# A change to a kernel

A Trainium2 kernel in raw Bass. Each change is traced through the code before it is run; then its result is given, and at the end why.

## The inputs

From the reference program:

~~~python
D_MODEL = 1024
BATCH = 1
SEQ = 256
DEPTH = 2
GRID_W = 64
CTX_LEN = 256
EPS = 1e-6
FOURIER_HEADS = 4
FOURIER_HEAD_DIM = D_MODEL // 8
FOURIER_WIDTH = FOURIER_HEADS * FOURIER_HEAD_DIM
HEAD_DIM = 64
N_Q_HEADS = (D_MODEL // 2) // HEAD_DIM
N_KV_HEADS = 2
GQA_GROUP = N_Q_HEADS // N_KV_HEADS
ATTN_WIDTH = N_Q_HEADS * HEAD_DIM
KV_WIDTH = N_KV_HEADS * HEAD_DIM
Q_END = FOURIER_WIDTH + ATTN_WIDTH
IN_WIDTH = Q_END + 2 * KV_WIDTH
MIX_WIDTH = FOURIER_WIDTH + ATTN_WIDTH
WINDOW = 128
BLOCK = 128
ROPE_THETA = 10000.0
POOL_WINDOWS = (2, 4, 8, 16)
POOL_GROUP = D_MODEL // len(POOL_WINDOWS)
FFN_HIDDEN = ((-(-8 * D_MODEL // 3)) + 255) // 256 * 256
N_EVEN = (DEPTH + 1) // 2
N_ODD = DEPTH // 2
DEPTH_2 = 1
DN_HEADS = 8
DN_HEAD_DIM = 128
DN_W = DN_HEADS * DN_HEAD_DIM
DN_CONV = 4
DN_CHUNK = 64
NSA_HEADS = 16
NSA_GROUPS = 4
NSA_REP = NSA_HEADS // NSA_GROUPS
NSA_HEAD_DIM = 64
NSA_W = NSA_HEADS * NSA_HEAD_DIM
NSA_KV_W = NSA_GROUPS * NSA_HEAD_DIM
NEG = -1e30
def setup_inputs(seed=0):
    out = dict(first_inputs(seed))
    for name, value in second_inputs(seed + 1).items():
        if name != "x":
            out[name + "_2"] = value
    return out
def setup_inputs(seed=0):
    import zlib
    import numpy as np
    out = dict(_drawn_inputs(seed))
    spreads = {}
    factors = {'ctx': 2.927,
     'norm_mix_g': 3.026,
     'attn_sink': 64.0,
     'norm_mix_2': 4.391,
     'dn_out_norm_2': 8.0,
     'nsa_q_norm_2': 8.0,
     'nsa_k_norm_cmp_2': 200.0,
     'nsa_k_norm_slc_2': 92.262,
     'nsa_k_norm_win_2': 34.4,
     'cmp_pos_k_2': 8.0,
     'cmp_pos_v_2': 29.736,
     'norm_mlp_2': 12.586}
    for name, (base, spread) in spreads.items():
        noise = np.random.default_rng([zlib.crc32(name.encode()), seed]).standard_normal(out[name].shape)
        drawn = base * np.exp(spread * noise) if base else spread * noise
        out[name] = __import__('jax').numpy.asarray(drawn.astype(out[name].dtype))
    for name, factor in factors.items():
        out[name] = (out[name] * factor).astype(out[name].dtype)
    return out
~~~

## The kernel

This version passes the check below. Parts that the changes do not touch are left out, as marked.

~~~python
from contextlib import ExitStack
import numpy as np
import concourse.bass as bass
from concourse import mybir
F32 = mybir.dt.float32
F32R = mybir.dt.float32r
ALU = mybir.AluOpType
ACT = mybir.ActivationFunctionType
AX = mybir.AxisListType.X
D = 1024
T = 256
KT = 8
EPS = 1e-6
# ... lines 14 to 25 left out
def weight_plan():
    p = []
    def add(name, n, size=SLOT, split=True, first=0):
        p.extend((name, first + i, size, split) for i in range(n))
# ... lines 30 to 40 left out
    for layer in range(2):
# ... lines 42 to 44 left out
        for j in range(22):
            add(f"w13_{layer}", 1, first=j)
            if ADA_UP[layer](j):
                of, i = next(rows)
                add(f"adaT{of}", 1, split=False, first=i)
        for j in range(11):
            add(f"w2_{layer}", 1, first=j)
            if ADA_DOWN[layer](j):
                of, i = next(rows)
                add(f"adaT{of}", 1, split=False, first=i)
        if layer == 0:
# ... lines 56 to 66 stand in the diff
    add("gn", 8)
    add("gd", 8)
    add("wout2", 4)
    extra.append((len(p) + NSLOT, len(p) + 32, NEXTRA))
    add("up", 16)
    add("down", 16)
    return p, extra
COLS = {}
_at = 0
for _name, _n in [("c", 16), ("ab0", 48), ("ab1", 48), ("nm", 16), ("nf", 16), ("ps", 8), ("fg", 8),
# ... lines 77 to 96 left out
class Mark:
# ... lines 98 to 101 left out
    def up(self, *steps):
        self.n += 1
        for s in steps:
            assert self.value.setdefault(s, self.n) == self.n, s
        return self.sem, 1
    def note(self, step):
        assert self.value.setdefault(step, self.n) == self.n, step
    def now(self):
        return self.sem, self.n
    def at(self, *step):
        step = step[0] if len(step) == 1 else step
        return self.sem, self.value[step] if self.counted else 0
# ... lines 114 to 116 left out
    def wait_ge(self, sem, value):
        if self.seen.get(id(sem), 0) < value:
            self.seen[id(sem)] = value
            self.eng.wait_ge(sem, value)
# ... lines 121 to 129 left out
    def take(self, *until):
        i = self.n % self.count
        self.n += 1
        before, self.until[i] = self.until[i], until
        return i, before
class Flow:
# ... lines 136 to 160 left out
    def used(self, c):
# ... lines 162 to 175 left out
    def take(self, name, ahead=AHEAD):
        n = self.unit
        c, o, size = UNITS[n]
        assert PLAN[c][0] == name, (name, PLAN[c])
        if o == 0:
            assert c == self.chunk, (name, c, self.chunk)
            self.chunk += 1
        self.unit += 1
        new = self.split_to(n)
        for k in range(n + 1, min(n + ahead + 1, len(UNITS))):
            if k >= self.split:
                if self.uheld[k % NUNIT] or not self.may_load(UNITS[k][0]):
                    break
                new += self.split_to(k)
        self.fetch()
        return n, new
    def done(self, n):
        self.uheld[n % NUNIT] = False
# ... lines 194 to 196 left out
PLAN, EXTRA = weight_plan()
NS = NSLOT + NEXTRA
def slots_of_plan():
    slot_of, earlier = [], []
    last = [-1] * NS
# ... lines 202 to 206 left out
        last[m] = c
# ... lines 208 to 224 left out
NORMS = ("mix0", "ctx", "ffn0", "mix1", "ffn1", "fin", "mix2", "mlp2")
# ... lines 226 to 229 left out
def program(nc, a):
    ctx = ExitStack()
    with ctx:
        area = [ctx]
        def sb(name, shape, dt=F32):
            return area[-1].enter_context(nc.sbuf_tensor("sb_" + name, shape, dt))
        def gap(n, size):
            sb(f"gap{n}", [128, size // 4])
        def sem(name):
            return ctx.enter_context(nc.semaphore(name))
# ... lines 240 to 243 left out
        bank = [ctx.enter_context(nc.psum_tensor(f"bank{i}", [128, 512], F32)) for i in range(8)]
        RG, RO, RA = (0, 1, 2), (3, 7), (4, 5, 6)
        RGS, RAS = (0, 1), (2, 4, 5, 6)
        pe, act, dve, pool = Mark(sem("s_pe")), Mark(sem("s_act")), Mark(sem("s_dve")), Mark(sem("s_pool"))
        hi_done, lo_dve = Mark(sem("s_hi")), Mark(sem("s_lo_dve"))
        s_slot = [sem(f"s_slot{i}") for i in range(NS)]
        s_col, s_con0, s_x, s_c, s_ctx, s_con1, s_con2 = [sem(f"s_in{i}") for i in range(7)]
# ... lines 251 to 257 left out
        xh = sb("xh", [128, KT, T], F32R)
        xl = sb("xl", [128, KT, T], F32R)
        sq = sb("sq", [128, KT, T])
        tmp = sb("tmp", [128, 6, T])
        dev = sb("dev", [128, 8, 2])
        mods = sb("mods", [128, 2, 48])
        cmod = sb("cmod", [128, 16])
        scl = sb("scl", [128, 8, 8])
# ... lines 266 to 301 left out
        z8 = sb("z8", [128, 8, T])
# ... lines 303 to 311 left out
        gt = sb("gt", [128, 2, 64])
        beta = sb("beta", [128, 2, 8])
        gg = sb("gg", [128, 2, 8])
        ea = sb("ea", [128, 8])
        gate = sb("gate", [128, 2, 48])
        gw = sb("gw", [128, 2, 2, 8])
        qg = sb("qg", [128, 8])
# ... lines 319 to 367 left out
        def K(name, lo=0, hi=None):
            i, s, e = CON[name]
            return con[i][:, s + lo:(e if hi is None else s + hi)]
        def C(name, lo=0, hi=None):
            s, e = COLS[name]
            return col[:, s + lo:(e if hi is None else s + hi)]
        def columns(ap, n=128):
            return ap.to_broadcast([128, n])
        def flat(ap):
            return ap.rearrange("p a t -> p (a t)")
# ... lines 378 to 384 left out
        def unit_of(n):
            c, o, size = UNITS[n]
            return chunk(c)[:, o:o + size], whi[:, n % NUNIT, 0:size], wlo[:, n % NUNIT, 0:size]
        def lo_done(n):
            return lo_dve.at(n)
        ones, ident = K("ones"), K("ident")
# ... lines 391 to 411 left out
        def ps_of(step):
            return bank[bank_of.get(step, 0)]
        def ta_of(step):
            return tmp[:, act_tmp.get(step, 0), :]
        def tv_of(step):
            return tmp[:, 3 + dve_tmp.get(step, 0), :]
        def tensor_program(te):
            P, F = Waiter(te), Flow()
            turn, until_of = {}, {}
            def take(of, step, *until):
                b = of[turn.get(of, 0) % len(of)]
                turn[of] = turn.get(of, 0) + 1
                for mark, s in until_of.get(b, ()):
                    P.wait_ge(*mark.at(s))
                until_of[b] = until
                bank_of[step] = b
                return bank[b]
            def mm3(out, wh, wl, rh, rl, start, stop, skip=False):
                te.matmul(out, wh, rh, start=start, stop=False, skip_group_check=skip)
                te.matmul(out, wh, rl, start=False, stop=False, skip_group_check=skip)
                return te.matmul(out, wl, rh, start=False, stop=stop, skip_group_check=skip)
            def product(n, rh, rl, ready, out):
                _, hi, lo = unit_of(n)
                P.wait_ge(*lo_done(n))
# ... lines 436 to 445 left out
            def mean_square(norm, k):
                if k == 0:
                    for t in range(2):
                        take(RA, ("ms", norm, t), (act, ("sd", norm)))
                P.wait_ge(*act.at("sq", norm, k))
                for t in range(2):
                    end = te.matmul(ps_of(("ms", norm, t))[:, t:t + 1], sq[:, k, t * 128:(t + 1) * 128], ones[:, 0:1], start=k == 0, stop=k == KT - 1)
                if k == KT - 1:
                    end.then_inc(*pe.up(("ms", norm)))
            idles = iter(range(100))
            def idle(n):
                for _ in range(n):
                    ps = take(RA, ("idle", next(idles)))
                    te.matmul(ps[:, 0:T], ident, con[0][:, 0:T], start=True, stop=True)
            def mean_square_rest(norm):
                ps = take(RA, ("ms", norm, 0), (act, ("sd", norm)))
                bank_of[("ms", norm, 1)] = bank_of[("ms", norm, 0)]
                P.wait_ge(*pool.at("sum", norm, KT - 2))
                for t in range(2):
                    te.matmul(ps[:, t:t + 1], sq[:, 0, t * 128:(t + 1) * 128], ones[:, 0:1], start=t == 0, stop=False, skip_group_check=True)
                idle(2)
                P.wait_ge(*act.at("sq", norm, KT - 1))
# ... lines 468 to 481 stand in the diff
                    te.transpose(ps[:, t * 128:(t + 1) * 128], ident, ident)
            def opening(name, norm, outs, steps):
                us = [F.take(name)[0] for _ in outs]
                for u in us:
                    P.wait_ge(*lo_done(u))
                for k in range(KT):
                    c = slice(k * 128, (k + 1) * 128)
                    P.wait_ge(*act.at("xh", norm, k))
                    for u, (out, clear) in zip(us, outs):
                        _, hi, lo = unit_of(u)
# ... lines 492 to 494 left out
                    for u, (out, _), step in zip(us, outs, steps):
                        _, hi, _ = unit_of(u)
                        end = te.matmul(out, hi[:, c], xl[:, k, :], start=False, stop=k == KT - 1, skip_group_check=True)
                        if k == KT - 1:
                            end.then_inc(*pe.up(step, ("unit", u)))
# ... lines 500 to 559 left out
            _, hi, lo = unit_of(u)
# ... lines 561 to 632 left out
            for j in range(8):
                u, _ = F.take("mixout")
                ps = take(RG, ("mo", j), (dve, ("h", "ffn0", j)))
                product(u, ah, al, "a", ps[:, 0:T]).then_inc(*pe.up(("mo", j), ("unit", u)))
# ... lines 637 to 639 left out
            def swiglu(layer, norm, after):
# ... lines 641 to 645 left out
                for j in range(NH0):
# ... lines 647 to 649 left out
                    for e in range(2 if j else 0):
                        u, _ = F.take(f"w13_{layer}")
                        product(u, xh, xl, norm, ps[:, e * T:(e + 1) * T]).then_inc(*pe.up(("up", layer, j, e), ("unit", u)))
# ... lines 653 to 656 left out
                for j in range(8):
                    ps = take(RG, ("down", layer, j), (dve, ("h", after, j)))
                    for k in range(NH0):
                        if n % 8 == 0:
                            u, _ = F.take(f"w2_{layer}")
                            _, hi, lo = unit_of(u)
                            P.wait_ge(*lo_done(u))
                        P.wait_ge(*dve.at("hid", layer, k))
                        c = slice((n % 8) * 128, (n % 8 + 1) * 128)
                        end = mm3(ps[:, 0:T], hi[:, c], lo[:, c], hh[:, k, :], hl[:, k, :], k == 0, k == NH0 - 1)
                        steps = [("unit", u)] * (n % 8 == 7) + [("down", layer, j)] * (k == NH0 - 1)
                        if steps:
                            end.then_inc(*pe.up(*steps))
                        if n % 8 == 7:
                            F.done(u)
# ... lines 672 to 680 stand in the diff
                    u, _ = F.take("poolw", 1)
                    _, hi, lo = unit_of(u)
                    P.wait_ge(*lo_done(u))
                for t in range(2):
                    ps = take(RG, ("z", g, t), (act, ("z", g, t)))
                    q = slice(t * 128, (t + 1) * 128)
                    for c in range(2):
                        P.wait_ge(*dve.at("mix1", 2 * g + c))
                        o = (g % 2) * 512 + c * T
                        end = mm3(ps[:, 0:T], xh[:, 2 * g + c, q], xl[:, 2 * g + c, q], hi[:, o:o + T], lo[:, o:o + T], c == 0, c == 1)
                    end.then_inc(*pe.up(("z", g, t), ("unit", u)) if g % 2 and t else pe.up(("z", g, t)))
# ... lines 692 to 697 left out
            for j in range(8):
                ps = take(RG, ("pool", j), (dve, ("h", "ffn1", j)))
                for t in range(2):
                    P.wait_ge(*act.at("z", j // 2, t))
                    o = (j // 2 * 2 + t) * T
                    end = te.matmul(ps[:, 0:T], z8[:, j // 2 * 2 + t, (j % 2) * 128:(j % 2 + 1) * 128], w[:, o:o + T], start=t == 0, stop=t == 1)
                end.then_inc(*pe.up(("pool", j)))
            F.used(c_pool)
            pe.note("poolm")
            mean_square_rest("ffn1")
# ... lines 708 to 728 stand in the diff
                for e in range(2):
                    P.wait_ge(*act.at("f1sq", j - 1 + e))
                    end = column_sums(lambda t: hs[:, t, 2 * e:2 * e + 2], sq[:, (j - 1 + e) % 4, :], 0, heads2)
                end.then_inc(*pe.up(("hs", j)))
            def f1_spread(j):
                ps = take(RA, ("hb", j), (dve, ("nq", j)))
# ... lines 735 to 742 left out
            def f1(j):
                u, _ = F.take("f1")
                ps = take(RG, ("f1", j), (act, ("f1", j)))
                product(u, xh, xl, "mix2", ps[:, 0:T]).then_inc(*pe.up(("f1", j), ("unit", u)))
                if j == 6:
                    compressed2(0)
                if j < 12 and j % 2 == 0 and j > 0:
                    f1_squares(j - 1)
                if j < 12 and j % 2 and j > 1:
                    f1_spread(j - 2)
            def hidden(e):
                ps = take(RO, ("hidden", e), (act, ("hidden", e)))
                P.wait_ge(*dve.at("blocks", e))
                for half in range(2):
# ... lines 757 to 763 left out
                    end.then_inc(*pe.up(("cw1", 2 * e + half)))
# ... lines 765 to 839 left out
            def values2(e):
                two = [take(RG, ("vsw", e, t), (act, ("vsw", e, t))) for t in range(2)]
                for k in range(KT):
                    if k % 4 == 0:
                        u, _ = F.take("tm1")
                        _, hi, lo = unit_of(u)
                        P.wait_ge(*lo_done(u))
                    c = slice((k % 4) * T, (k % 4 + 1) * T)
                    for t in range(2):
                        q = slice(t * 128, (t + 1) * 128)
                        end = mm3(two[t][:, 0:T], xh[:, k, q], xl[:, k, q], hi[:, c], lo[:, c], k == 0, k == KT - 1)
# ... lines 851 to 857 stand in the diff
            compressed(0)
            for j in (5, 6, 7):
                f1(j)
            hidden(1)
            f1(8)
            compressed(1)
# ... lines 864 to 1023 left out
            for p2 in range(4):
# ... lines 1025 to 1032 left out
                if p2 == 0:
                    sums = take(RO, "odss", (dve, "odvar"))[:, 0:16].rearrange("p (t n) -> p t n", t=2)
# ... lines 1035 to 1068 left out
            for j in range(8):
                ps = take(RG, ("mdown", j), (dve, ("out", j)))
                for k in range(NH2):
                    if n % 8 == 0:
                        u, _ = F.take("down")
                        _, hi, lo = unit_of(u)
# ... lines 1075 to 1083 left out
        def scalar_program(sc):
            A, F = Waiter(sc), Flow()
            temps = Turns(3)
            def temp(step, *until):
                i, before = temps.take(*until)
                for mark, s in before:
                    A.wait_ge(*mark.at(s))
                act_tmp[step] = i
                return tmp[:, i, :]
            def split(units):
                for n in units:
                    x, hi, _ = unit_of(n)
# ... lines 1096 to 1099 left out
            def weights(name, ahead=AHEAD):
                n, new = F.take(name, ahead)
                split(new)
                F.done(n)
            def square(norm, k, src, landed_, free):
                if k == 0:
                    A.wait_ge(s_con0, 16)
                    sc.activation(warm[:, :], ones[:, 0:1], ACT.Sqrt).then_inc(*act.up())
                    if free:
                        A.wait_ge(*pe.at(free))
                A.wait_ge(*landed_)
                sc.activation(sq[:, k, :], src[:, k, :], ACT.Square).then_inc(*act.up(("sq", norm, k)))
            def deviation(norm):
                d = dev[:, NORMS.index(norm), :]
                A.wait_ge(*pe.at("ms", norm))
                if norm in ("mix0", "ctx", "mix2"):
                    for t in range(2):
                        sc.activation(d[:, t:t + 1], ps_of(("ms", norm, t))[:, t:t + 1], ACT.Sqrt, bias=C("eps"), scale=1.0 / D).then_inc(*act.up(*[("sd", norm)] * t))
                else:
                    sc.activation(d, ps_of(("ms", norm, 0))[:, 0:2], ACT.Sqrt, bias=C("eps"), scale=1.0 / D).then_inc(*act.up(("sd", norm)))
# ... lines 1120 to 1177 left out
            for i in range(N0 + 3):
# ... lines 1179 to 1203 left out
                if 0 <= i - 3 < N0:
                    j, t = PAIRS0[i - 3]
                    if t == 1:
                        A.wait_ge(*pe.at("pv", i - 3))
                        sc.activation(ah[:, 4 + j, :], ps_of(("o", j))[:, 0:T], ACT.Copy).then_inc(*act.up(("ah", 4 + j)))
# ... lines 1209 to 1214 left out
            def swiglu(layer, norm, after, free):
# ... lines 1216 to 1222 left out
                def store(j):
# ... lines 1224 to 1227 left out
                    sc.activation(hh[:, j, :], ta_of(("silu", layer, j)), ACT.Copy).then_inc(*act.up(("hh", layer, j)))
                for j in range(NH0):
# ... lines 1230 to 1232 left out
                    sc.activation(temp(("silu", layer, j), (dve, ("hid", layer, j))), ps_of(("up", layer, j))[:, 0:T], ACT.Silu).then_inc(*act.up(("silu", layer, j)))
# ... lines 1234 to 1238 left out
                n = 0
                for j in range(8):
                    for k in range(NH0):
                        if n % 8 == 0:
                            weights(f"w2_{layer}")
                        if n % 16 == 15 and ADA_DOWN[layer](n // 16):
# ... lines 1245 to 1250 stand in the diff
            for g in range(4):
                if g % 2 == 0:
                    weights("poolw", 1)
                for t in range(2):
                    A.wait_ge(*pe.at("z", g, t))
                    sc.activation(z8[:, 2 * g + t, :], ps_of(("z", g, t))[:, 0:T], ACT.Copy).then_inc(*act.up(("z", g, t)))
            c = F.raw("poolm")
            for j in range(8):
                square("ffn1", j, h, dve.at("h", "ffn1", j), ("ms", "mix1"))
# ... lines 1260 to 1284 stand in the diff
                    A.wait_ge(*pe.at("hb", j - 4))
                sc.activation(flat(hdev[:, j // 2 % 2, :, :]), ps_of(("hs", j))[:, 0:8], ACT.Sqrt, bias=C("eps"), scale=1.0 / 64).then_inc(*act.up(("hsd", j)))
            def f1(j):
                weights("f1")
                if j == 6:
                    compressed2()
                if j < 12 and j % 2 == 0 and j > 0:
                    f1_deviation(j - 1)
                A.wait_ge(*pe.at("f1", j))
                ps = ps_of(("f1", j))[:, 0:T]
                if j >= 12:
                    sc.activation(kcv[:, j - 12, :], ps, ACT.Copy).then_inc(*act.up(("f1", j)))
                    return
                if j < 4:
                    A.wait_ge(*pe.at("ms", "mix2"))
                else:
                    A.wait_ge(*pe.at("hs", (j - 4) // 2 * 2 + 1))
                sc.activation(sq[:, j % 4, :], ps, ACT.Square).then_inc(*act.up(("f1sq", j)))
                dst = nq[:, j, :] if j < 8 else ksw[:, j - 8, :]
                sc.activation(dst, ps, ACT.Copy).then_inc(*act.up(("f1", j)))
            def hidden(e):
                for half in range(2):
                    F.used(F.raw("cw1"))
                A.wait_ge(*pe.at("cw1", 2 * e + 1))
                if e:
                    A.wait_ge(*pe.at("hidT", 0))
                sc.activation(hrow[:, :], ps_of(("hidden", e))[:, 0:128], ACT.Copy).then_inc(*act.up(("hidden", e)))
            def compressed(e):
                A.wait_ge(*dve.at("cubic", e))
                sc.activation(hx[:, 1, :], hx[:, 1, :], ACT.Tanh, scale=float(np.sqrt(2.0 / np.pi))).then_inc(*act.up(("gelu", e)))
            def compressed2():
                A.wait_ge(*pe.at("kcmp"))
                sc.activation(hx[:, 2, :], ps_of("kcmp")[:, 0:60], ACT.Square).then_inc(*act.up("kcsq"))
                A.wait_ge(*dve.at("kcvar"))
                sc.activation(hx[:, 0, :], hx[:, 2, :], ACT.Sqrt).then_inc(*act.up("kcsd"))
            def cmp_scores(t):
                A.wait_ge(*dve.at("cmax", t))
                pv = pcs[:, t, :, 0:15]
                sc.activation(pv, pv, ACT.Exp).then_inc(*act.up(("cexp", t)))
            def cmp_turn(t):
                A.wait_ge(*pe.at("ptc", t))
                sc.activation(ptc[:, :, t, :], ps_of(("ptc", t))[:, :].rearrange("p (g q) -> p g q", g=4), ACT.Copy).then_inc(*act.up(("ptc", t)))
            def attn_head(i):
                if i < N2:
# ... lines 1329 to 1331 left out
                    for u in range(2):
                        for t, (lo, hi) in enumerate(CUTS):
                            p = ss[:, i % 3, u, lo:hi]
                            sc.activation(p, p, ACT.Exp, bias=x[:, 1, u, t:t + 1], scale=slope((2 * aa + u) * 4 + r), accum_out=x[:, 2, u, t:t + 1]).then_inc(*act.up(("nsexp", i, u, t)))
            def attn_tail(i):
                if 0 <= i - 2 < N2:
                    if i - 2 >= 2:
                        A.wait_ge(*pe.at("npv", i - 4))
                    for u in range(2):
                        A.wait_ge(*pe.at("npt", i - 2, u))
                        sc.activation(pt2[:, i % 2, u, :], ps_of(("npt", i - 2, u))[:, 0:384], ACT.Copy).then_inc(*act.up(("npt", i - 2, u)))
                if 0 <= i - 3 < N2:
                    aa, r, e = PAIRS2[i - 3]
                    j = aa * 4 + r
                    if e == 1:
                        A.wait_ge(*pe.at("npv", i - 3))
                        sc.activation(onh[:, j, :], ps_of(("no", j))[:, 0:T], ACT.Copy).then_inc(*act.up(("onh", j)))
            def values2(e):
                weights("tm1")
                weights("tm1")
# ... lines 1352 to 1358 stand in the diff
            compressed(0)
            for j in (5, 6, 7):
                f1(j)
            hidden(1)
            f1(8)
            compressed(1)
# ... lines 1365 to 1378 left out
            def f2_later(s):
                j = F2[s - 2] if 0 <= s - 2 < 24 else -1
                if j >= 16:
# ... lines 1382 to 1384 left out
                    for t in range(2):
                        sc.activation(vtm[:, j - 16, t, :], ps_of(("vt", j))[:, t * 128:(t + 1) * 128], ACT.Copy,
                                      scale=kroot[:, t, j - 16:j - 15]).then_inc(*act.up(*[("vt", j)] * t))
                if s == 11:
                    A.wait_ge(*dve.at("qkv", 15))
                    sc.activation(kroot[:, :, :], ksum[:, :, :], ACT.Sqrt, scale=0.25).then_inc(*act.up("kroot"))
                if 0 <= s - 1 < 24:
                    j = F2[s - 1]
                    src = qk[:, j, :] if j < 16 else sq[:, j % 8, :]
                    A.wait_ge(*dve.at("f2", j))
                    sc.activation(temp(("f2", j), (dve, ("conv", j))), src, ACT.Tanh, scale=0.5).then_inc(*act.up(("f2", j)))
# ... lines 1396 to 1508 left out
        def vector_program(ve):
            V, F = Waiter(ve), Flow()
            temps = Turns(3)
            def temp(step, until):
                i, before = temps.take((dve, until))
                for mark, s in before:
                    V.wait_ge(*mark.at(s))
                dve_tmp[step] = i
                return tmp[:, 3 + i, :]
            def split(units):
                for n in units:
                    x, hi, lo = unit_of(n)
                    V.wait_ge(*hi_done.at(n))
                    ve.tensor_tensor(lo, x, hi.bitcast(F32), ALU.subtract).then_inc(*lo_dve.up(n))
            def weights(name, ahead=AHEAD):
                n, new = F.take(name, ahead)
                split(new)
                F.done(n)
            def inverse_deviation(norm):
                d = dev[:, NORMS.index(norm), :]
                V.wait_ge(*act.at("sd", norm))
                ve.reciprocal(d, d).then_inc(*dve.up(("rs", norm)))
            def apply(norm, src, scale, shift, hi, lo):
                r = ps_of(("spread", norm))[:, 0:T]
                V.wait_ge(*pe.at("spread", norm))
                V.wait_ge(*dve.now())
                for k in range(KT + 1):
                    if k < KT:
                        ve.scalar_tensor_tensor(temp((norm, k), (norm, k)), src[:, k, :], scale[:, k:k + 1], r,
                                                ALU.mult, ALU.mult).then_inc(*dve.up(("r", norm, k), *[("used", norm)] * (k == KT - 1)))
                    if k > 0:
                        V.wait_ge(*act.at("xh", norm, k - 1))
                        x, y = tv_of((norm, k - 1)), hi[:, k - 1, :].bitcast(F32)
                        if shift is not None:
                            ve.scalar_tensor_tensor(lo[:, k - 1, :], x, shift[:, k - 1:k], y, ALU.add, ALU.subtract).then_inc(*dve.up((norm, k - 1)))
                        else:
                            ve.tensor_tensor(lo[:, k - 1, :], x, y, ALU.subtract).then_inc(*dve.up((norm, k - 1)))
# ... lines 1546 to 1563 left out
            for i in range(4):
# ... lines 1565 to 1567 left out
                for u in range(2):
                    jj = 8 + 2 * i + u
                    x = chunk(c)[:, u * 1024:(u + 1) * 1024]
                    bias = C("ab0", jj, jj + 1)
# ... lines 1572 to 1680 left out
                    ve.tensor_tensor(r, r, ps_of(("up", layer, j))[:, T:2 * T], ALU.mult).then_inc(*dve.up(("prod", layer, j)))
# ... lines 1682 to 1700 left out
            V.wait_ge(*dve.now())
            scaled(3, C("nm", 8, 16), mods[:, 1, 8:16])
            ve.tensor_tensor(gcol[:, :], mods[:, 1, 16:24], C("ps"), ALU.mult).then_inc(*dve.up("gcol"))
            scaled(4, C("nf", 8, 16), mods[:, 1, 32:40])
            inverse_deviation("mix1")
            apply("mix1", h, scl[:, 3, :], mods[:, 1, 0:8], xh, xl)
            for g in range(0, 4, 2):
                weights("poolw", 1)
            c = F.raw("poolm")
            for j in range(8):
                V.wait_ge(*dve.at("gcol"))
                residual("ffn1", j, "pool", gcol[:, j:j + 1])
# ... lines 1713 to 1751 stand in the diff
                ve.reciprocal(d, d).then_inc(*dve.up(("hrs", j)))
            def unit_rms(j):
                V.wait_ge(*pe.at("hb", j))
                for e, i in enumerate((j - 1, j)):
                    d = nq[:, i, :] if i < 8 else ksw[:, i - 8, :]
                    gain = qg[:, i:i + 1] if i < 8 else C("kns") if i < 10 else C("knw")
                    V.wait_ge(*act.at("f1", i))
                    ve.scalar_tensor_tensor(d, d, gain, ps_of(("hb", j))[:, e * T:(e + 1) * T], ALU.mult, ALU.mult).then_inc(*dve.up(("nq", i)))
            def f1(j):
                weights("f1")
                if j < 12 and j % 2 and j > 1:
                    f1_inverse(j - 2)
                if j < 12 and j % 2 == 0 and j > 2:
                    unit_rms(j - 3)
                if j == 6:
                    compressed_keys()
                if j == 10:
                    compressed_values()
            def blocks(e):
# ... lines 1771 to 1773 left out
                if e:
                    V.wait_ge(*pe.at("cw1", 1))
                for u in range(2):
                    p = slice(64 * u, 64 * u + 64)
                    for aa in range(2):
                        for lh in range(2):
                            src = kcv[p, 2 * e + aa, 16 * lh:16 * lh + 240].rearrange("p (c l) -> p l c", l=16)
                            pb = pos[p, 16 * lh:16 * lh + 16].unsqueeze(2).to_broadcast([64, 16, 15])
                            o = 30 * u + 15 * aa
                            ve.tensor_tensor(bk[p, 16 * lh:16 * lh + 16, o:o + 15], src, pb, ALU.add).then_inc(*dve.up(*[("blocks", e)] * ((u, aa, lh) == (1, 1, 1))))
# ... lines 1784 to 1820 left out
            def cmp_scores(t):
# ... lines 1822 to 1824 left out
                for u in range(2):
                    bias = K("cbias", (t * 2 + u) * 120, (t * 2 + u + 1) * 120)
# ... lines 1827 to 1836 left out
            def cmp_weigh(t):
# ... lines 1838 to 1847 left out
                if t == 0:
                    V.wait_ge(*dve.now())
                    ve.tensor_scalar(cst[:, 2, :], cst[:, 2, :], K("valid"), None, ALU.mult).then_inc(*dve.up())
                V.wait_ge(*dve.now())
                ve.tensor_tensor(pv, pv, cst[:, 2, :].unsqueeze(2).to_broadcast([128, 16, 15]), ALU.mult).then_inc(*dve.up(("pc", t)))
            def ns_scores(i):
# ... lines 1854 to 1862 left out
                V.wait_ge(*dve.now())
                n = i // 2
                ve.tensor_tensor(x[:, 1, :, :], x[:, 0, :, :], K("nslope", 2 * n, 2 * n + 2).unsqueeze(2).to_broadcast([128, 2, 2]), ALU.mult).then_inc(*dve.up(("nsneg", i)))
            def ns_weigh(i):
# ... lines 1867 to 1869 left out
                ve.reciprocal(x[:, 3, :, :], x[:, 2, :, :]).then_inc(*dve.up())
                V.wait_ge(*dve.now())
# ... lines 1872 to 1875 left out
                if i < N2:
                    ns_scores(i)
            def attn_tail(i):
                if 0 <= i - 3 < N2:
                    aa, r, e = PAIRS2[i - 3]
                    j = aa * 4 + r
# ... lines 1882 to 1893 stand in the diff
            f1(4)
            compressed(0)
            for j in (5, 6, 7):
                f1(j)
            for half in range(2):
                F.used(F.raw("cw1"))
# ... lines 1900 to 2011 left out
                ve.tensor_tensor(XY[:, n, 0, :, :], id64, blocks4(ps_of(("first", n))), ALU.subtract).then_inc(*dve.up(("X", 0, n)))
# ... lines 2013 to 2089 left out
            def store(j):
# ... lines 2091 to 2094 left out
                ve.tensor_tensor(hl2[:, j, :], ta_of(("relu", j)), hh2[:, j, :].bitcast(F32), ALU.subtract).then_inc(*dve.up(("mhid", j)))
# ... lines 2096 to 2108 left out
        def gpsimd_program(gp):
            G = Waiter(gp)
            def regions(before):
                G.wait_ge(*pe.at(before))
                G.wait_ge(*act.at(before))
                G.wait_ge(*dve.at(before))
            def sums(norm):
                for k in range(1, KT - 1):
                    G.wait_ge(*act.at("sq", norm, k))
                    if k > 1:
                        G.wait_ge(*pool.at("sum", norm, k - 1))
                    gp.tensor_tensor(sq[:, 0, :], sq[:, 0, :], sq[:, k, :], ALU.add).then_inc(*pool.up(("sum", norm, k)))
            for i in range(N0):
                total = st[:, 64 + 2 * i:66 + 2 * i].unsqueeze(2).to_broadcast([128, 2, 128])
                G.wait_ge(*dve.at("w", i))
                if i == 0:
                    G.wait_ge(*dve.at("ctx", 7))
# ... lines 2126 to 2133 stand in the diff
            gp.memset(pcs[:, :, :, :], 0.0).then_inc(*pool.up("pcs"))
            pool.note("f1")
            regions("f1")
            for i in range(N2):
                x = nst[:, i % 4, 3, :, :].rearrange("p u t -> p (u t)").unsqueeze(2).to_broadcast([128, 4, 128])
                G.wait_ge(*dve.at("nw", i))
                if i > 1:
                    G.wait_ge(*pe.at("npt", i - 2, 1))
                gp.tensor_tensor(dg2[:, i % 2, :, :], ident.unsqueeze(1).to_broadcast([128, 4, 128]), x, ALU.mult).then_inc(*pool.up(("dg2", i)))
            pool.note("f2")
            regions("f2")
            def decay(hd):
                G.wait_ge(*act.at("decay", hd))
                gp.tensor_tensor(Ebuf[:, hd % 2, :], Ebuf[:, hd % 2, :], K("mge"), ALU.mult).then_inc(*pool.up(("E", hd)))
            def level_mask(lv, n):
                msk = K("lev", lv * 64, lv * 64 + 64).unsqueeze(1).to_broadcast([128, 4, 64])
                G.wait_ge(*dve.at("W", 2 * n + 1))
                if lv == 1:
                    G.wait_ge(*pe.at("first", n))
                    G.wait_ge(*dve.at("Y", 0, n))
                if lv > 1:
                    G.wait_ge(*pe.at("lup", lv - 1, n))
                gp.tensor_tensor(four(Wl, n), four(Wb, n)[:, :, 0:64], msk, ALU.mult).then_inc(*pool.up(("mask", lv, n)))
            G.wait_ge(s_con2, 16)
# ... lines 2158 to 2166 left out
            G.wait_ge(*pool.now())
            gp.memset(Ys[64:128, :, 0:64], 0.0).then_inc(*pool.up("zeros"))
            pool.note("delta")
            sums("mlp2")
        def sync_program(sp):
            S = Waiter(sp)
            def consumed(c):
                name, i, _, split = PLAN[c]
# ... lines 2175 to 2206 left out
        for walk, _ in engines:
# ... lines 2208 to 2284 left out
    end = np.arange(15) * 16 + 31
# ... lines 2286 to 2305 left out
    sc = 1.0 / np.sqrt(256.0 * 128)
    cn, sn = np.cos(a2) * sc, -np.sin(a2) * sc
    return np.concatenate([np.cos(a1), np.sin(a1), cn[:128], cn[128:], sn[:128], sn[128:]], 1).astype(np.float32)
def pool_tables():
    out = np.zeros((4, 128, 2, 256), np.float32)
    t = np.arange(256)
    for g, w in enumerate((2, 4, 8, 16)):
        lo, hi = np.clip(t - w // 2, 0, 256), np.clip(t + w // 2, 0, 256)
# ... lines 2314 to 2398 left out
~~~

## The check

Each version is built for the chip and then run in the instruction-level simulator with its race detector on. The run must end, and the outputs must be finite and agree with the reference within bounds. A version can fail by a data race, a semaphore race, a deadlock, NaN or inf, wrong values, a read of memory that it has not written, or a refusal by the build. The simulator fills memory that was never written with NaN and refuses most reads of bytes that still belong to an earlier tile. The race detector takes semaphore waits and drains, with what follows from them, as order. Queue order serves between TensorE's matmuls and transposes, except in the row-tile case below; on another engine it does not order a compute instruction's write after an earlier compute instruction's read, whatever the distance. It also counts as data races, when nothing orders them, two engines on one PSUM bank and 32-partition quadrant, reads included; two matmuls from different row tiles of one tiling mode into one bank and quadrant; and two Pool instructions in which different Q7 cores both read or both write the same 16 partitions, the cores being counted from each operand's start partition. A wait on an engine's compute instruction covers its earlier compute instructions. Most reads of SBUF or PSUM bytes last written under another tensor's name are refused, padding included.

## Change 1, to the kernel above

~~~diff
--- before.py
+++ after.py
@@ -56,11 +56,12 @@
             add("poolw", 1)
             add("poolm", 1, split=False)
     extra.append((start, len(p), NEXTRA))
-    add("tm0", 1, 512)
-    for i, n in ((0, 4), (4, 2), (6, 2)):
+    for i, n in ((0, 2), (2, 2), (4, 2), (6, 2)):
         add("f1", n, first=i)
-        if i < 6:
-            add("cw1", 2, split=False, first=i // 2)
+        if i == 0:
+            add("tm0", 1, 512)
+        elif i < 6:
+            add("cw1", 2, split=False, first=i - 2)
     add("tm1", 2)
     add("f2", 12)
     add("f3", 4)
@@ -468,14 +469,31 @@
                 for t in range(2):
                     end = te.matmul(ps[:, t:t + 1], sq[:, KT - 1, t * 128:(t + 1) * 128], ones[:, 0:1], start=False, stop=True, skip_group_check=True)
                 end.then_inc(*pe.up(("ms", norm)))
-            def spread(norm):
+            def mean_squares_last():
+                ps = take(RA, ("ms", "fin", 0), (dve, "finvar"))
+                def part(i, k, src, first, last):
+                    for t in range(2):
+                        end = te.matmul(ps[:, 2 * i + t:2 * i + t + 1], src[:, k, t * 128:(t + 1) * 128], ones[:, 0:1],
+                                        start=first and t == 0, stop=last, skip_group_check=True)
+                    return end
+                P.wait_ge(*pool.at("sum", "fin", KT - 2))
+                part(0, 0, sq, True, False)
+                P.wait_ge(*pool.at("sum", "mix2", KT - 2))
+                part(1, 0, z8, False, False)
+                idle(1)
+                P.wait_ge(*act.at("sq", "fin", KT - 1))
+                part(0, KT - 1, sq, False, True).then_inc(*pe.up(("ms", "fin")))
+                P.wait_ge(*act.at("sq", "mix2", KT - 1))
+                part(1, KT - 1, z8, False, True).then_inc(*pe.up(("ms", "mix2")))
+                idle(1)
+            def spread(norm, slot=None):
                 ps = take(RO, ("spread", norm), (dve, ("used", norm)))
-                idle(2 * (norm not in ("mix0", "ctx")))
+                idle(2 * (norm not in ("mix0", "ctx", "fin")))
                 P.wait_ge(*dve.at("rs", norm))
                 for t in range(2):
-                    end = te.matmul(ps[:, t * 128:(t + 1) * 128], columns(dev[:, NORMS.index(norm), t:t + 1]), ident, start=True, stop=True)
+                    end = te.matmul(ps[:, t * 128:(t + 1) * 128], columns(dev[:, NORMS.index(norm) if slot is None else slot, t:t + 1]), ident, start=True, stop=True)
                 end.then_inc(*pe.up(("spread", norm)))
-                idle(2 * (norm not in ("mix0", "ctx")))
+                idle(2 * (norm not in ("mix0", "ctx", "fin")))
             def pace():
                 ps = take(RA, ("idle", next(idles)))
                 for t in range(2):
@@ -672,9 +690,13 @@
                             if n % 16 == 15 and ADA_DOWN[layer](n // 16):
                                 ada_later()
                         n += 1
-                mean_square_rest(after)
+                if layer == 0:
+                    mean_square_rest(after)
+                else:
+                    mean_squares_last()
                 pe.note(("hid", layer))
-                spread(after)
+                if layer == 0:
+                    spread(after)
             swiglu(0, "ffn0", "mix1")
             for g in range(4):
                 if g % 2 == 0:
@@ -708,21 +730,23 @@
             spread("ffn1")
             swiglu(1, "ffn1", "fin")
             pe.note("block1")
-            for k in range(KT):
-                mean_square("mix2", k)
-            spread("mix2")
-            u, _ = F.take("tm0")
-            _, hi, lo = unit_of(u)
-            P.wait_ge(*lo_done(u))
-            for t in range(2):
-                ps = take(RG, ("gt", t), (dve, ("gt", t)))
-                q = slice(t * 128, (t + 1) * 128)
+            spread("mix2", 0)
+            def gates():
+                u, _ = F.take("tm0")
+                _, hi, lo = unit_of(u)
+                P.wait_ge(*lo_done(u))
+                ps = take(RG, "gtT", (act, "gtT"))[0:64, 0:T]
                 for k in range(KT):
-                    P.wait_ge(*dve.at("mix2", k))
                     c = slice(k * 64, (k + 1) * 64)
-                    end = mm3(ps[:, 0:64], xh[:, k, q], xl[:, k, q], hi[:, c], lo[:, c], k == 0, k == KT - 1)
-                end.then_inc(*pe.up(("gt", t), ("unit", u)) if t else pe.up(("gt", t)))
-            F.done(u)
+                    end = mm3(ps, hi[:, c], lo[:, c], xh[:, k, :], xl[:, k, :], k == 0, k == KT - 1)
+                end.then_inc(*pe.up("gtT", ("unit", u)))
+                F.done(u)
+            def gates_turned():
+                ps = take(RA, "gt", (dve, "gt"))
+                P.wait_ge(*act.at("gtT"))
+                for t in range(2):
+                    end = te.transpose(ps[:, t * 64:(t + 1) * 64], ta_of("gtT")[0:64, t * 128:(t + 1) * 128], ident[0:64, 0:64])
+                end.then_inc(*pe.up("gt"))
             def f1_squares(j):
                 ps = take(RA, ("hs", j), (act, ("hsd", j)))
                 hs = ps[:, 0:8].rearrange("p (t c) -> p t c", t=2)
@@ -851,7 +875,15 @@
                     if k % 4 == 3:
                         end.then_inc(*pe.up(("unit", u), ("vsw", e)) if k == 7 else pe.up(("unit", u)))
                         F.done(u)
-            for j in (12, 13, 14, 15, 0, 1, 2, 3):
+            kv = [take(RG, ("f1", j), (act, ("f1", j)))[:, 0:T] for j in (12, 13)]
+            opening("f1", "mix2", [(ps, True) for ps in kv], [("f1", j) for j in (12, 13)])
+            spread("fin")
+            for j in (14, 15):
+                f1(j)
+            gates()
+            f1(0)
+            gates_turned()
+            for j in (1, 2, 3):
                 f1(j)
             hidden(0)
             f1(4)
@@ -1245,6 +1277,9 @@
                             ada_later()
                         n += 1
                     square(after, j, h, dve.at("h", after, j), ("ms", norm))
+                    if layer == 1:
+                        A.wait_ge(*pe.at("poolm"))
+                        sc.activation(z8[:, j, :], h[:, j, :], ACT.Square, scale=C("fg")[:, j:j + 1]).then_inc(*act.up(("sq", "mix2", j)))
             swiglu(0, "ffn0", "mix1", "layer0")
             deviation("mix1")
             upper("mix1", mods[:, 1, 0:8], xh, ("x", "ffn0"))
@@ -1260,25 +1295,31 @@
             F.used(c)
             swiglu(1, "ffn1", "fin", ("x", "mix1"))
             act.note("block1")
-            deviation("fin")
-            for k in range(KT):
-                square("mix2", k, h, dve.at("h", "mix2", k), ("ms", "fin"))
-            deviation("mix2")
+            d = dev[:, 5:7, :]
+            A.wait_ge(*dve.at("fina"))
+            sc.activation(d[:, 0, :], d[:, 0, :], ACT.Sqrt).then_inc(*act.up())
+            A.wait_ge(*dve.at("finvar"))
+            sc.activation(d[:, 1, :], d[:, 1, :], ACT.Sqrt, bias=C("eps"), scale=1.0 / D).then_inc(*act.up("finsd"))
             upper("mix2", None, xh, ("x", "ffn1"))
             A.wait_ge(*pe.at("block1"))
             A.wait_ge(*dve.at("block1"))
             sc.dma_start(con[2][:, :], a["con2"]).then_inc(s_con2, 16)
-            weights("tm0")
-            A.wait_ge(*dve.at("gt", 1))
-            sc.activation(beta[:, :, :], gt[:, :, 0:8], ACT.Tanh, scale=0.5).then_inc(*act.up("beta"))
-            sc.activation(gate[:, :, :], gt[:, :, 16:64], ACT.Tanh, scale=0.5).then_inc(*act.up("gate"))
-            A.wait_ge(*dve.at("dt"))
-            sc.activation(gw[:, 0, :, :], gt[:, :, 8:16], ACT.Abs).then_inc(*act.up())
-            A.wait_ge(*act.now())
-            sc.activation(gw[:, 0, :, :], gw[:, 0, :, :], ACT.Exp, scale=-1.0).then_inc(*act.up("dtexp"))
-            sc.activation(ea[:, :], C("alog"), ACT.Exp).then_inc(*act.up("ea"))
-            A.wait_ge(*dve.at("dt1"))
-            sc.activation(gw[:, 1, :, :], gw[:, 1, :, :], ACT.Ln).then_inc(*act.up("dtln"))
+            def gates():
+                weights("tm0")
+                A.wait_ge(*pe.at("gtT"))
+                sc.activation(temp("gtT", (pe, "gt"))[0:64, :], ps_of("gtT")[0:64, 0:T], ACT.Copy).then_inc(*act.up("gtT"))
+            def gates2():
+                A.wait_ge(*dve.at("gt"))
+                sc.activation(beta[:, :, :], gt[:, :, 0:8], ACT.Tanh, scale=0.5).then_inc(*act.up("beta"))
+                sc.activation(gate[:, :, :], gt[:, :, 16:64], ACT.Tanh, scale=0.5).then_inc(*act.up("gate"))
+                A.wait_ge(*dve.at("dt"))
+                sc.activation(gw[:, 0, :, :], gt[:, :, 8:16], ACT.Abs).then_inc(*act.up())
+                A.wait_ge(*act.now())
+                sc.activation(gw[:, 0, :, :], gw[:, 0, :, :], ACT.Exp, scale=-1.0).then_inc(*act.up("dtexp"))
+                sc.activation(ea[:, :], C("alog"), ACT.Exp).then_inc(*act.up("ea"))
+            def gates3():
+                A.wait_ge(*dve.at("dt1"))
+                sc.activation(gw[:, 1, :, :], gw[:, 1, :, :], ACT.Ln).then_inc(*act.up("dtln"))
             def f1_deviation(j):
                 A.wait_ge(*pe.at("hs", j))
                 if j > 3:
@@ -1352,7 +1393,14 @@
                 A.wait_ge(*pe.at("vsw", e))
                 for t in range(2):
                     sc.activation(vsw[:, e, t, :], ps_of(("vsw", e, t))[:, 0:T], ACT.Copy).then_inc(*act.up(("vsw", e, t)))
-            for j in (12, 13, 14, 15, 0, 1, 2, 3):
+            for j in (12, 13, 14, 15):
+                f1(j)
+            gates()
+            f1(0)
+            gates2()
+            f1(1)
+            gates3()
+            for j in (2, 3):
                 f1(j)
             hidden(0)
             f1(4)
@@ -1713,39 +1761,52 @@
             F.used(c)
             swiglu(1, "ffn1", "fin", 4)
             dve.note("block1")
-            inverse_deviation("fin")
-            V.wait_ge(*pe.at("spread", "fin"))
-            for k in range(KT):
-                ve.scalar_tensor_tensor(h[:, k, :], h[:, k, :], C("fg")[:, k:k + 1], ps_of(("spread", "fin"))[:, 0:T],
-                                        ALU.mult, ALU.mult).then_inc(*dve.up(("h", "mix2", k), *[("used", "fin")] * (k == KT - 1)))
-            inverse_deviation("mix2")
-            apply("mix2", h, C("nm2"), None, xh, xl)
+            ve.tensor_tensor(scl[:, 5, :], C("fg"), C("nm2"), ALU.mult).then_inc(*dve.up())
+            sums = ps_of(("ms", "fin", 0))
+            da, db, ra = dev[:, 5, :], dev[:, 6, :], dev[:, 7, :]
+            V.wait_ge(*pe.at("ms", "fin"))
+            ve.tensor_scalar(da, sums[:, 0:2], 1.0 / D, EPS, ALU.mult, ALU.add).then_inc(*dve.up())
+            V.wait_ge(*dve.now())
+            ve.reciprocal(ra, da).then_inc(*dve.up("fina"))
+            V.wait_ge(*dve.now())
+            V.wait_ge(*pe.at("ms", "mix2"))
+            ve.tensor_tensor(db, sums[:, 2:4], ra, ALU.mult).then_inc(*dve.up("finvar"))
+            V.wait_ge(*act.at("finsd"))
+            ve.reciprocal(flat(dev[:, 5:7, :]), flat(dev[:, 5:7, :])).then_inc(*dve.up(("rs", "fin")))
+            V.wait_ge(*dve.now())
+            ve.tensor_tensor(dev[:, 0, :], da, db, ALU.mult).then_inc(*dve.up(("rs", "mix2")))
+            apply("mix2", h, scl[:, 5, :], None, xh, xl)
             V.wait_ge(*pe.at("block1"))
             V.wait_ge(*act.at("block1"))
-            weights("tm0")
-            for t in range(2):
-                V.wait_ge(*pe.at("gt", t))
-                ve.tensor_copy(gt[:, t, :], ps_of(("gt", t))[:, 0:64]).then_inc(*dve.up(("gt", t)))
-            V.wait_ge(*act.at("beta"))
-            ve.tensor_scalar(beta[:, :, :], beta[:, :, :], 1.0, 0.5, ALU.add, ALU.mult).then_inc(*dve.up("beta"))
-            V.wait_ge(*act.at("gate"))
-            ve.tensor_scalar(gate[:, :, :], gate[:, :, :], 1.0, 0.5, ALU.add, ALU.mult).then_inc(*dve.up("gate"))
-            V.wait_ge(*dve.at("gt", 1))
-            ve.tensor_tensor(gt[:, 0, 8:16], gt[:, 0, 8:16], C("dtb"), ALU.add).then_inc(*dve.up())
-            ve.tensor_tensor(gt[:, 1, 8:16], gt[:, 1, 8:16], C("dtb"), ALU.add).then_inc(*dve.up("dt"))
-            V.wait_ge(*act.at("dtexp"))
-            ve.tensor_scalar(gw[:, 1, :, :], gw[:, 0, :, :], 1.0, None, ALU.add).then_inc(*dve.up("dt1"))
-            V.wait_ge(*dve.at("dt"))
-            ve.tensor_scalar(gg[:, :, :], gt[:, :, 8:16], 0.0, None, ALU.max).then_inc(*dve.up())
-            V.wait_ge(*act.at("dtln"))
-            V.wait_ge(*dve.now())
-            ve.tensor_tensor(gg[:, :, :], gg[:, :, :], gw[:, 1, :, :], ALU.add).then_inc(*dve.up())
-            V.wait_ge(*act.at("ea"))
-            V.wait_ge(*dve.now())
-            for t in range(2):
-                ve.scalar_tensor_tensor(gg[:, t, :], gg[:, t, :], -1.0, ea[:, :], ALU.mult, ALU.mult).then_inc(*dve.up(("gg", t)))
-            V.wait_ge(s_con2, 16)
-            ve.tensor_scalar(qg[:, :], K("invs"), C("qn"), None, ALU.mult).then_inc(*dve.up("qg"))
+            def residual_normed(k):
+                V.wait_ge(*pe.at("spread", "fin"))
+                ve.scalar_tensor_tensor(h[:, k, :], h[:, k, :], C("fg")[:, k:k + 1], ps_of(("spread", "fin"))[:, 0:T],
+                                        ALU.mult, ALU.mult).then_inc(*dve.up(*[("used", "fin")] * (k == KT - 1)))
+            def gates():
+                V.wait_ge(*pe.at("gt"))
+                ve.tensor_copy(gt[:, :, :], ps_of("gt")[:, 0:128].rearrange("p (t c) -> p t c", t=2)).then_inc(*dve.up("gt"))
+                V.wait_ge(*dve.now())
+                ve.tensor_tensor(gt[:, 0, 8:16], gt[:, 0, 8:16], C("dtb"), ALU.add).then_inc(*dve.up())
+                ve.tensor_tensor(gt[:, 1, 8:16], gt[:, 1, 8:16], C("dtb"), ALU.add).then_inc(*dve.up("dt"))
+                V.wait_ge(s_con2, 16)
+                ve.tensor_scalar(qg[:, :], K("invs"), C("qn"), None, ALU.mult).then_inc(*dve.up("qg"))
+            def gates2():
+                V.wait_ge(*act.at("beta"))
+                ve.tensor_scalar(beta[:, :, :], beta[:, :, :], 1.0, 0.5, ALU.add, ALU.mult).then_inc(*dve.up("beta"))
+                V.wait_ge(*act.at("gate"))
+                ve.tensor_scalar(gate[:, :, :], gate[:, :, :], 1.0, 0.5, ALU.add, ALU.mult).then_inc(*dve.up("gate"))
+                V.wait_ge(*act.at("dtexp"))
+                ve.tensor_scalar(gw[:, 1, :, :], gw[:, 0, :, :], 1.0, None, ALU.add).then_inc(*dve.up("dt1"))
+                V.wait_ge(*dve.at("dt"))
+                ve.tensor_scalar(gg[:, :, :], gt[:, :, 8:16], 0.0, None, ALU.max).then_inc(*dve.up("dtmax"))
+            def gates3():
+                V.wait_ge(*act.at("dtln"))
+                V.wait_ge(*dve.at("dtmax"))
+                ve.tensor_tensor(gg[:, :, :], gg[:, :, :], gw[:, 1, :, :], ALU.add).then_inc(*dve.up())
+                V.wait_ge(*act.at("ea"))
+                V.wait_ge(*dve.now())
+                for t in range(2):
+                    ve.scalar_tensor_tensor(gg[:, t, :], gg[:, t, :], -1.0, ea[:, :], ALU.mult, ALU.mult).then_inc(*dve.up(("gg", t)))
             def f1_inverse(j):
                 d = flat(hdev[:, j // 2 % 2, :, :])
                 V.wait_ge(*act.at("hsd", j))
@@ -1882,12 +1943,20 @@
                     if e == 1:
                         V.wait_ge(*act.at("onh", j))
                         ve.tensor_tensor(onl[:, j, :], ps_of(("no", j))[:, 0:T], onh[:, j, :].bitcast(F32), ALU.subtract).then_inc(*dve.up(("on", j)))
-            V.wait_ge(*dve.at("qg"))
             for j in (12, 13, 14, 15):
                 f1(j)
+                residual_normed(2 * (j - 12))
+                residual_normed(2 * (j - 12) + 1)
+            weights("tm0")
+            f1(0)
+            gates()
+            f1(1)
+            gates2()
             blocks(0)
-            for j in (0, 1, 2, 3):
-                f1(j)
+            f1(2)
+            gates3()
+            f1(3)
+            V.wait_ge(*dve.at("qg"))
             for half in range(2):
                 F.used(F.raw("cw1"))
             blocks(1)
@@ -2126,8 +2195,14 @@
                 if i > 1:
                     G.wait_ge(*pe.at("pt", i - 2, 1))
                 gp.tensor_tensor(dg0[:, i % 2, :, :], ident.unsqueeze(1).to_broadcast([128, 2, 128]), total, ALU.mult).then_inc(*pool.up(("dg0", i)))
-            for norm in ("ffn0", "mix1", "ffn1", "fin"):
+            for norm in ("ffn0", "mix1", "ffn1"):
                 sums(norm)
+            for k in range(1, KT - 1):
+                for norm, src in (("fin", sq), ("mix2", z8)):
+                    G.wait_ge(*act.at("sq", norm, k))
+                    if k > 1:
+                        G.wait_ge(*pool.at("sum", norm, k - 1))
+                    gp.tensor_tensor(src[:, 0, :], src[:, 0, :], src[:, k, :], ALU.add).then_inc(*pool.up(("sum", norm, k)))
             regions("block1")
             gp.memset(hvx[:, :, :, :], 0.0).then_inc(*pool.up("hvx"))
             gp.memset(bk[:, :, :], 0.0).then_inc(*pool.up("bk"))
~~~

### Trace

1. The hunks, in order.
- Plan: units now come as f1 0-1, tm0, f1 2-3, cw1 0-1, f1 4-5, cw1 2-3, f1 6-7.
- PE `mean_squares_last`: one RA bank, columns 0:4, reads `sq` and `z8`, released on (dve,"finvar").
- PE `spread` gains `slot`; `swiglu` layer 1 drops `spread(after)`.
- PE `spread("mix2", 0)`, `gates` (RG bank, [64,256]), `gates_turned` (RA bank).
- PE order: `opening` for f1 12 and 13, `spread("fin")`, f1 14, 15, gates, f1 0.
- ACT: squares into `z8`; two Sqrt on `dev[:, 5:7]`; gates split in three.
- DVE: `scl[:, 5]`, `dev` slots 5, 6, 7, 0; `residual_normed`; gates split; `blocks(0)` and the "qg" wait moved.
- Pool: sums for "fin" and "mix2" interleaved.

2. Does the plan match the takes? With two units per f1 chunk (w13 and mixout take 1024-wide units in the same way), chunks 0-1 give j=12..15, then tm0, then chunks 2-3 give j=0..3, then cw1. The new cw1 index `first=i - 2` gives 0 at i=2 and 2 at i=4; the old `i // 2` gave 0 and 2. PE takes f1, f1 (opening), f1(14), f1(15), tm0, f1(0). ACT and DVE take 12..15, tm0, f1(0). All three agree. Whether `opening` calls `F.done` lies in omitted lines.

3. The squares in `z8`. The previous reader is the PE "pool" matmul; `A.wait_ge(*pe.at("poolm"))` orders the ACT write after it. The operand is `h[:, j]`, already waited on by the preceding `square`. The scale `C("fg")[:, j:j + 1]` is a [128,1] pointer, which the Trainium skill, "ScalarE: Activation LUTs", allows. `z8` is allocated by `sb` in the omitted region around line 302. If its bytes are shared with the FFN hidden tensors, which the down matmuls still read at that time, the write would conflict; the allocation lines are left out.

4. Pool sums. k=1: waits act ("sq","fin",1), adds `sq[:,1]` into `sq[:,0]`; waits ("sq","mix2",1), adds `z8[:,1]` into `z8[:,0]`. The second instruction has no pool wait, but it touches another tensor, and each operand starts at partition 0, so each core keeps its own 16 partitions. k=2: fin waits pool ("sum","fin",1), mix2 waits ("sum","mix2",1). k=6 gives the steps `KT - 2` that PE waits on. ACT's write of slice 7 is disjoint from the Pool operands.

5. PSUM accumulation in `mean_squares_last`. `start=first and t == 0` is true on the first matmul alone. By the Trainium skill, "PSUM — Partial Sum Buffer", that clears the written-bits of the bank, so columns 1, 2 and 3 are overwritten at their first write and accumulate at the second. Does `idle(1)` clear these bits? `take(RA, ...)` rotates over banks 4, 5, 6: the sums take one, the first idle the next, the last idle the third. Neither lands on the sums bank, and the accumulation stands.

6. Reads of that bank. PE writes column group 0 finally with `part(0, KT - 1, sq, False, True).then_inc(*pe.up(("ms", "fin")))`. It then waits only `act.at("sq", "mix2", KT - 1)` and issues `part(1, KT - 1, z8, False, True)`, two matmuls into columns 2 and 3 of the same bank, all 128 partitions. On DVE:
`V.wait_ge(*pe.at("ms", "fin"))`, then `ve.tensor_scalar(da, sums[:, 0:2], 1.0 / D, EPS, ...)`.
The wait `V.wait_ge(*pe.at("ms", "mix2"))` comes later, after the reciprocal, in front of the read of `sums[:, 2:4]`.
Is the DVE read of columns 0:2 ordered against the PE writes of columns 2:4? The DVE wait has the value of ("ms","fin"), one below ("ms","mix2"), so it covers only earlier PE instructions. In the other direction, PE would need a wait that follows from the DVE read. Its sole wait is on ACT's z8 square for j=7, which follows dve ("h","fin",7) and pe "poolm". Both precede the `tensor_scalar` on their engines. ACT's wait on "fina" comes after that square. No chain joins the two accesses. The same page states that disjoint columns of one bank and quadrant still collide, and the check counts two engines on one bank and quadrant as a race. DVE is already parked on the "fin" wait when the increment fires, while PE goes straight on with the mix2 matmuls. This is an unordered PSUM bank conflict, present on every schedule.

7. The `dev` slots. DVE writes `da` (5), waits `dve.now()`, writes `ra` (7, "fina"). ACT's in-place Sqrt of slot 5 waits "fina", which covers DVE's read of `da`. DVE writes `db` (6) after `dve.now()` and pe ("ms","mix2"); ACT's second Sqrt waits "finvar". The joint reciprocal waits "finsd", which covers both roots. Slot 0 is written after `dve.now()`; PE's earlier read for "mix0" lies before pe ("ms","fin"). The arithmetic: rs_fin² = 1/da, so db = sum((h·fg)²)/da, and 1/sqrt(db/D+eps) is the mix2 factor. The product rs_fin·rs_mix2 with scale fg·nm2 on raw `h` reproduces the old result.

8. `scl[:, 5]`. It is written by DVE and read in `apply` after `V.wait_ge(*dve.now())`. Whether slot 5 has another user is in omitted lines.

9. `residual_normed` overwrites `h[:, k]`. ACT's squares of `h` precede "finsd", which DVE waited on. DVE's own read in `apply` step k is followed by waits on act ("xh","mix2",k), which must follow ("r","mix2",k) through `upper`, whose body is omitted. `spread("fin")` takes the other RO bank and waits ("rs","fin"); slot 5 is not rewritten afterwards.

10. Dropped wait `P.wait_ge(*dve.at("mix2", k))` in the gates. `opening` and `product` precede `gates` on PE and read the same `xl`; their waits on it are in omitted lines 436-445 and 492-494.

11. Gates and deadlock. PE "gtT" → ACT copy into a temp [64,256] → PE transposes of [64,128] into [128,64] at columns 0:64 and 64:128 → DVE copy after pe "gt". ACT `gates2` waits dve "gt" and "dt"; these need PE `gates_turned`, which follows PE f1(0), needing lo of that unit from a DVE split issued before DVE `gates`. `gates3` waits "dt1", produced in DVE `gates2` after DVE f1(1), whose look-ahead split may wait on `hi_done` of units ACT splits in its f1(1), before `gates3`. DVE f1(2) comes after "dt1". No cycle shows. `unit_rms` first runs at j=4, after the moved "qg" wait. `blocks(0)` now follows the `bk` and kcv producers by waits in omitted lines.

12. Weighing. Steps 2-5 and 7-11 close or rest on unseen lines. Step 6 rests wholly on printed lines: a DVE read and PE writes on one PSUM bank with no semaphore path between them. It occurs at the end of the layer-1 FFN, ahead of the gate code. The forecast is a data race reported on the sums bank of `mean_squares_last`.

Verdict before the run: it fails with a data race (chance of passing: 4 in 100).

### Result

The version failed with a data race.

~~~text
PsumBankConflict: PSUM bank conflict (core 0): DVE READ(bank4) and the earlier PE WRITE(bank4) both use PSUM bank 4, partitions 0-31, and nothing orders them: the earlier instruction is PE instruction #4058 and engine DVE is only synchronized with PE instructions through #4056.
Prior Instruction I-4913 :  PE Matmult out=[dt.float32@bank4_set+3:[[512, 128], [1, 1]]] in=[dt.float32@sb_con0_set:[[384, 128], [1, 1]], dt.float32@sb_z8_set+1920:[[2048, 128], [1, 128]]] start_tensor_calc=False stop_tensor_calc=True tile_size=(128, 128) tile_position=(0, 0)  update:S[s_pe]++1
Current Instruction I-13298 : DVE TensorScalarPtr wait:S[s_pe]>=247 out=[dt.float32@sb_dev_set+10:[[16, 128], [1, 2]]] in=[dt.float32@bank4_set:[[512, 128], [1, 2]], 0.0009765625, 0.000001] op0=AluOpType.mult reverse0=False op1=AluOpType.add reverse1=False apply_transpose=False is_tensor_scalar_addr=False is_scalar_tensor_tensor=False is_tensor_tensor_scan=False negate_second_output=False  update:S[s_dve]++1
~~~

## Trying a fix

Step 6 found this: DVE waits for s_pe 247, PE #4056, while PE #4058 writes bank4+3 from z8. The first read must wait for ("ms", "mix2"); this keeps the shared bank and its rotation, unlike a second bank.

~~~diff
--- before.py
+++ after.py
@@ -1765,10 +1765,9 @@
             sums = ps_of(("ms", "fin", 0))
             da, db, ra = dev[:, 5, :], dev[:, 6, :], dev[:, 7, :]
-            V.wait_ge(*pe.at("ms", "fin"))
+            V.wait_ge(*pe.at("ms", "mix2"))
             ve.tensor_scalar(da, sums[:, 0:2], 1.0 / D, EPS, ALU.mult, ALU.add).then_inc(*dve.up())
             V.wait_ge(*dve.now())
             ve.reciprocal(ra, da).then_inc(*dve.up("fina"))
             V.wait_ge(*dve.now())
-            V.wait_ge(*pe.at("ms", "mix2"))
             ve.tensor_tensor(db, sums[:, 2:4], ra, ALU.mult).then_inc(*dve.up("finvar"))
             V.wait_ge(*act.at("finsd"))
~~~

The wait covers all sums matmuls before either DVE read, and the bank's next PE use waits on "finvar". PE's mix2 sums need only ACT squares and Pool sums that precede "fina", so no cycle arises. No count or space changes. What remains is a fault hidden until now: left-out look-ahead for the unit of f1 13, the bytes of z8, or the waits on xl. These make a pass likely, not certain. Chance of passing: 77 in 100.

The patched version passed the check.

The run confirms that waiting for ("ms","mix2") before either read of the shared bank removes the conflict, and that no second fault was hidden in the simulator; the patched version was not run on a chip. It is a cure. It gives up the overlap of the first DVE `tensor_scalar` and `reciprocal`, and of ACT's first Sqrt on `dev`, with the last "mix2" matmuls.

## Why change 1 failed

The rule, from the check and the Trainium skill, "PSUM — Partial Sum Buffer": two engines on one bank and quadrant need an order, even on disjoint columns. A chip would be harmed where the accesses overlap: that page reports a collision error and wrong read data (not run on a chip). The earlier `mean_square_rest` was safe because its single increment follows the last write to the bank.

The trace in hindsight. Step 6 decided it, and the run of the failing version confirmed it.

Steps 2 (`F.done` in `opening`, two units per chunk), 3 (`z8` allocation), 8 (`scl[:, 5]`), 9 (`upper`), 10 (waits on `xl`) and 11 (`blocks(0)`) rested on left-out lines. The patched version changes none of those places and passes, so in the simulator these doubts close. The trace named no second fault.

To carry over. When two results are packed into one PSUM bank and signalled separately, check that every ScalarE or VectorE access to the bank is ordered against every matmul into the same bank and quadrant, not only against the matmuls into its own columns. Either the access waits for the matmul, or the matmul waits for the access. Results in different banks, or in different quadrants of one bank, need no such order.
